# A change to a kernel

A Trainium2 kernel in raw Bass. Each change is traced through the code before it is run; then its result is given, and at the end why.

## The inputs

From the reference program:

~~~python
D_MODEL = 2048
BATCH = 1
SEQ = 1024
DEPTH = 1
D_MIX = D_MODEL
D_HGRN = D_MIX // 2
D_GLA = D_MIX - D_HGRN
HGRN_DK = 128
HGRN_HEADS = D_HGRN // HGRN_DK
HGRN_DV = D_HGRN // HGRN_HEADS
GLA_HEADS = 4
GLA_DK_TOTAL = D_GLA // 2
GLA_DK = GLA_DK_TOTAL // GLA_HEADS
GLA_DV = D_GLA // GLA_HEADS
GLA_GATE_RANK = 16
GLA_GATE_TAU = 16.0
PLE_DIM = 256
CHUNK = 64
EPS = 1e-6
IN_SPLITS = [D_HGRN, D_HGRN, D_HGRN, D_HGRN,
             GLA_DK_TOTAL, GLA_DK_TOTAL, D_GLA, D_GLA,
             GLA_GATE_RANK]
D_IN = sum(IN_SPLITS)
kernel_name = "hgrn2_gla_parallel_heads_ple"
_drawn_inputs = setup_inputs
def setup_inputs(seed: int = 0) -> dict:
    key = jax.random.key(seed)
    ks = jax.random.split(key, 16)
    f32 = jnp.float32
    nrm = lambda k, shape, s: (jax.random.normal(k, shape, f32) * s)
    gain = lambda k, shape: 1.0 + 0.02 * jax.random.normal(k, shape, f32)
    return {
        "x": jax.random.normal(ks[0], (BATCH, SEQ, D_MODEL), f32),
        "p": jax.random.normal(ks[1], (DEPTH, BATCH, SEQ, PLE_DIM), f32),
        "norm_mix_w": gain(ks[2], (DEPTH, D_MODEL)),
        "w_in": nrm(ks[3], (DEPTH, D_MODEL, D_IN), D_MODEL ** -0.5),
        "hgrn_lb": nrm(ks[4], (DEPTH + 1, D_HGRN), 0.1),
        "gla_gate_w2": nrm(ks[5], (DEPTH, GLA_GATE_RANK, GLA_DK_TOTAL), GLA_GATE_RANK ** -0.5),
        "gla_gate_b": nrm(ks[6], (DEPTH, GLA_DK_TOTAL), 0.01),
        "hgrn_norm_w": gain(ks[7], (DEPTH, D_HGRN)),
        "gla_norm_w": gain(ks[8], (DEPTH, D_GLA)),
        "w_out": nrm(ks[9], (DEPTH, D_MIX, D_MODEL), D_MIX ** -0.5),
        "ple_proj": nrm(ks[10], (DEPTH, PLE_DIM, D_MODEL), PLE_DIM ** -0.5),
        "ple_norm_w": gain(ks[11], (DEPTH, D_MODEL)),
        "ple_gate_norm_w": gain(ks[12], (DEPTH, D_MODEL)),
        "ple_gate_w": nrm(ks[13], (DEPTH, D_MODEL, D_MODEL), D_MODEL ** -0.5),
        "ple_gate_b": nrm(ks[14], (DEPTH, D_MODEL), 0.01),
        "final_norm_w": gain(ks[15], (D_MODEL,)),
    }
def setup_inputs(seed=0):
    import zlib
    import numpy as np
    out = dict(_drawn_inputs(seed))
    spreads = {}
    factors = {'norm_mix_w': 3.28,
     'hgrn_lb': 8.0,
     'gla_gate_b': 30.002,
     'hgrn_norm_w': 86.989,
     'gla_norm_w': 91.462,
     'ple_norm_w': 200.0,
     'ple_gate_norm_w': 64.0,
     'ple_gate_b': 200.0,
     'final_norm_w': 20.712}
    for name, (base, spread) in spreads.items():
        noise = np.random.default_rng([zlib.crc32(name.encode()), seed]).standard_normal(out[name].shape)
        drawn = base * np.exp(spread * noise) if base else spread * noise
        out[name] = __import__('jax').numpy.asarray(drawn.astype(out[name].dtype))
    for name, factor in factors.items():
        out[name] = (out[name] * factor).astype(out[name].dtype)
    return out
~~~

## The kernel

This version passes the check below. Parts that the changes do not touch are left out, as marked.

~~~python
from contextlib import ExitStack
import numpy as np
import concourse.bass as bass
from concourse import mybir
F32 = mybir.dt.float32
F32R = mybir.dt.float32r
U8 = mybir.dt.uint8
ALU = mybir.AluOpType
ACT = mybir.ActivationFunctionType
AX = mybir.AxisListType
P = 128
SEQ, D = 1024, 2048
KT = D // P
HALVES = 2
TH = SEQ // HALVES
C = 128
NC_ = TH // C
LEVELS = 7
NH, NG = 8, 4
HEADS = NH + NG
PLE = 256
RANK = 16
# ... lines 23 to 39 left out
HK = KT // 2
# ... lines 41 to 43 left out
OUT_TILES = [(h, c0 + c, 4 * what + c // 2, c % 2)
# ... lines 45 to 80 left out
class Steps:
    def __init__(self, eng, sem, spacer):
        self.eng, self.sem, self.n, self.spacer = eng, sem, 0, spacer
    def mark(self, ins):
        ins.then_inc(self.sem, 1)
        self.n += 1
    def wait(self):
        if self.n:
            self.eng.wait_ge(self.sem, self.n)
    def space(self):
        self.wait()
# ... lines 92 to 98 left out
def build(nc, x_feat, p, slabs, w_glr, w2, vec, lb_rows, masks, restart, ident_d, out, e_scratch, y_scratch, w_sums, t_sums):
    with ExitStack() as ctx:
        def sb(name, shape, dt=F32):
            return ctx.enter_context(nc.sbuf_tensor(name, shape, dt))
        def sem(name):
            return ctx.enter_context(nc.semaphore(name))
        act_hi = sb("act_hi", [P, KT, TH], F32R)
        act_lo = sb("act_lo", [P, KT, TH], F32R)
        feat = sb("feat", [P, KT, TH])
        w_hi = [sb(f"w_hi{i}", [P, 2, 1024], F32R) for i in range(2)]
        w_lo = [sb(f"w_lo{i}", [P, 2, 1024], F32R) for i in range(2)]
        w_raw = [sb(f"w_raw{j}", [P, 1024]) for j in range(2)]
        work = sb("work", [P, 22, TH])
        def unit(i, n=1):
            v = work[:, i:i + n, :]
            return v.rearrange("p n t -> p (n t)")
        state_h = sb("state_h", [P, NH * P])
# ... lines 116 to 125 stand in the diff
        ones = sb("ones", [P, P])
        v_feat = unit(0, 2)
        q_t, k_t, b_t = unit(2), unit(3), unit(4)
        qb, kt = unit(5), unit(6)
        junk = unit(5, 2)
        kt_pos = unit(7)
        v_pos = unit(8, 2)
        on_pos = unit(10, 2)
# ... lines 134 to 154 left out
        x_sq = [unit(4), unit(5), unit(6), unit(16)] + [t[:, i * TH:(i + 1) * TH] for t in (state_h, state_g) for i in range(2)]
        r_x0 = unit(6)
        p_raw = [unit(10, 2), unit(12, 2)]
        mask_f32 = work[:, 17:21, :].rearrange("p n t -> p (n t)")[:, 0:LEVELS * TH // 2]
        glr_raw = work[:, 17:21, :].rearrange("p n t -> p (n t)")[:, 4 * TH - KT * RANK:]
        x1_sq, r_x1 = r_e0[:, :], r_e0[:, :]
        xt_sb = [state_h[:, 0:TH], state_h[:, TH:2 * TH]]
        h_sum = [sq_sum[:, :], state_g[:, 0:TH]]
# ... lines 163 to 177 stand in the diff
        pgn = vecs[:, 16:32]
        head_vec = vecs[:, 32:32 + 3 * HEADS]
        g_vec = vecs[:, 32 + 3 * HEADS:32 + 3 * HEADS + 3 * KT]
        lb_sb = sb("lb_sb", [P, 2, NH])
        lb_t = sb("lb_t", [P, 2, NH])
        hv_now = sb("hv_now", [P, 4])
        hv_rec = sb("hv_rec", [P, 4])
        gv_now = sb("gv_now", [P, 2, 4])
        small = sb("small", [P, 64])
# ... lines 187 to 194 left out
        tr_ps, ms_ps = bank("tr"), bank("ms")
# ... lines 196 to 206 left out
        first_loaded = sem("first_loaded")
        x_loaded = [sem(f"x_loaded{i}") for i in range(4)]
        x_even = sem("x_even")
        x_squared, x_added, xn_ready = sem("x_squared"), sem("x_added"), sem("xn_ready")
        raw_loaded = [sem("raw_loaded0"), sem("raw_loaded1")]
# ... lines 212 to 217 stand in the diff
        copied, summed = sem("copied"), sem("summed")
        t_copied, t_summed = sem("t_copied"), sem("t_summed")
        t_in_loaded = [sem(f"t_in_loaded{i}") for i in range(T_BUFS)]
# ... lines 221 to 226 left out
        hv_ready = sem("hv_ready")
# ... lines 228 to 299 left out
        def _(sp):
            W_OUT = E_SLABS + I_SLABS
            def load_slab(g, half=0):
# ... lines 303 to 312 left out
                    if g >= s_gate(0):
                        row = W_OUT + KT + (g - s_gate(0)) % KT
                    at = [slabs[row, j] for j in range(2)]
# ... lines 316 to 321 stand in the diff
            def store_y(h, R, k0, nb):
                sp.wait_ge(y_ready, R + 2)
                sp.dma_start(y_scratch[h, bass.ds(k0, nb), :, :].rearrange("k p n -> p k n"),
                             y_tiles[:, 0:nb * TH].rearrange("p (k n) -> p k n", k=nb)).then_inc(y_stored, 16)
            def load_y(h, q):
                at = (4 * q + HK) % KT
                sp.dma_start(feat[:, at:at + 4, :], y_scratch[h, 4 * q:4 * q + 4].rearrange("k p n -> p k n")
                             ).then_inc(y_loaded[q], 16)
            for j in range(2):
                sp.wait_ge(w_lo_ready, j + 1)
                sp.dma_start(w_raw[j][:, :], slabs[0, j, :, :]).then_inc(raw_loaded[j], 16)
                sp.dma_start(p_raw[j], p[j]).then_inc(p_loaded[j], 16)
# ... lines 334 to 336 left out
            for dst, src in ((ident[:, :], ident_d), (vecs[:, :], vec)):
                sp.dma_start(dst, src).then_inc(first_loaded, 16)
            for t in range(E_TILES):
                sp.wait_ge(acc_free[t % 2], tile_free(t // 2))
                sp.dma_start(e_scratch[t % 2 * KT + t // 2], e_buf[t % len(e_buf)]).then_inc(e_stored[t % len(e_buf)], 16)
# ... lines 342 to 348 stand in the diff
            load_slab(4)
            for q in range(4):
                sp.wait_ge(act_lo_ready, 4 * q + 4)
                load_x(1, q)
            load_slab(5)
            for h in range(HALVES):
                base = s_in(h)
                if h:
# ... lines 357 to 359 left out
                    sp.wait_ge(act_lo_ready, 2 * KT)
# ... lines 361 to 363 left out
                with sp.Fori(1, NH) as n:
                    for j in range(2, 6):
                        load_slab(n * SLABS_H + (base + j), h)
                    store_y(h, n + (h * HEADS - 1), n - 1, 1)
                for s in range(NH * SLABS_H + 2, NH * SLABS_H + 7):
                    load_slab(base + s)
                    if h and s < NH * SLABS_H + 6:
                        if s == NH * SLABS_H + 2:
# ... lines 372 to 384 stand in the diff
                    sp.wait_ge(xt_used, q - 1)
                sp.dma_start(xt_sb[q % 2], x_feat[h, c]).then_inc(xb_loaded[q % 2], 16)
            def load_e_again(j):
                if j >= len(e_back):
                    sp.wait_ge(e_added, j + 2 - len(e_back))
                sp.dma_start(e_back[j % len(e_back)], e_scratch[j]).then_inc(e_again[j % len(e_back)], 16)
            def load_e(h, c):
                q = h * KT + c
                if q >= 2:
                    sp.wait_ge(e_used, q - 1)
                sp.dma_start(e_in[c % 2], e_scratch[q]).then_inc(e_loaded[c % 2], 16)
            def store_out(h, n):
                sp.wait_ge(f_scaled, h * KT + (n + 1))
                sp.dma_start(out[h, n], (feat, work)[h][:, n, :]).then_inc(out_stored, 16)
# ... lines 399 to 402 left out
            for n in range(OUT_SLABS):
# ... lines 404 to 408 left out
                if n == 5:
                    store_y(1, HALVES * HEADS - 1, 2 * (NG - 1) + NH, 2)
                    sp.wait_ge(copied, HK * 64)
                    sp.wait_ge(summed, HK * 64)
                if n == 7:
                    for u in range(len(e_buf)):
                        sp.wait_ge(e_stored[u], len(range(u, E_TILES, len(e_buf))) * 16)
                for j in E_AT.get(n + 1, ()):
                    load_e_again(j)
                if n == 25:
                    sp.wait_ge(act_lo_ready, fill_no(14, HK - 1))
# ... lines 420 to 431 left out
            for n0, n1, done in ((0, 4, NC_), (4, N_TOK, 2 * NC_)):
                sp.wait_ge(tok_scaled, done)
                sp.dma_start(out[1, n0:n1].rearrange("k p n -> p k n"), work[:, n0:n1, :]).then_inc(out_stored, 16)
            for n in range(N_TOK, KT):
                sp.wait_ge(f_scaled, KT + (n + 1 - N_TOK))
                sp.dma_start(out[1, n], work[:, n, :]).then_inc(out_stored, 16)
            sp.wait_ge(out_stored, (HALVES * KT - N_TOK + 2) * 16)
        @block.gpsimd
        def _(pool):
# ... lines 441 to 486 left out
            def load_t(a, k):
                src = {10: T1, 11: T2, 12: T3, 13: T4, 14: y_scratch[1, HK:KT]}[a]
# ... lines 489 to 514 left out
        def _(pe):
# ... lines 516 to 519 left out
            def slab(g, par, pair, hooks=None, fill=None, frees=False, turned=False):
                hooks = hooks or {}
                pe.wait_ge(acc_free[par], pair + 1)
                for step in range(KT):
# ... lines 524 to 531 left out
                    last = passes(acc[par][:, :], w_hi[par][:, k // 8, cols], w_lo[par][:, k // 8, cols],
# ... lines 533 to 539 left out
            def out_parts(n, hooks):
# ... lines 541 to 543 left out
                for j in range(2):
# ... lines 545 to 550 left out
                    for k in range(HK):
# ... lines 552 to 555 left out
                        last = passes(bank[:, :], w_hi[par][:, j, cols], w_lo[par][:, j, cols],
                                      act_hi[:, place + k, :], act_lo[:, place + k, :],
                                      k == 0, k == HK - 1)
                        if k == HK - 1:
                            last.then_inc(acc_ready, 1)
                        elif n == OUT_SLABS - 1 and j == 1 and k % 2 == 1:
                            last.then_inc(act_free, 1)
                        if j * HK + k in hooks:
                            hooks[j * HK + k]()
            def v_transpose(R, nb, h, pair):
                pe.wait_ge(glrt_ready, h + 1)
                pe.wait_ge(acc_free[nb - 1], tile_free(pair))
                pe.wait_ge(y_ready, R + 1)
                for vb in range(nb):
                    for c in range(NC_):
                        last = nc.tensor.transpose((tr_ps, ms_ps)[vb][:, c * P:(c + 1) * P],
                                                   v_feat[:, vb * TH + c * C:vb * TH + (c + 1) * C], ident[:, :])
                last.then_inc(vtr_ready, 1)
            def k_transpose(R):
                pe.wait_ge(kt_ready, R + 1)
                pe.wait_ge(v_ready, R + 1)
                for c in range(NC_):
                    last = nc.tensor.transpose(tr_ps[:, c * P:(c + 1) * P], kt[:, c * C:(c + 1) * C], ident[:, :])
                last.then_inc(kttr_ready, 1)
                pe.wait_ge(qk_ready, R + 1)
                for c in range(NC_):
                    last = nc.tensor.matmul(ms_ps[:, c:c + 1], qk[:, c * C:(c + 1) * C], ones[:, 0:1],
                                            start=True, stop=True)
                last.then_inc(dgps_ready, 1)
            def so_view(nb, c):
                return so_ps[(c * nb) // NC_][:, (c * nb) % NC_ * P:((c * nb) % NC_ + nb) * P]
            def state_update(R, nb, h):
                pe.wait_ge(ktpos_ready, R + 1)
                pe.wait_ge(o_copied, R + 1)
                for c in range(NC_ - h):
                    last = nc.tensor.matmul(so_view(nb, c), kt_pos[:, c * P:(c + 1) * P],
                                            v_pos[:, c * nb * P:(c + 1) * nb * P], start=True, stop=True)
                last.then_inc(su_ready, 1)
            def level(R, l):
# ... lines 595 to 597 left out
                for c in range(2):
                    queries = x_lv[l % 3][:, 2 * C:4 * C].rearrange("p (b n) -> p b n", b=2)
                    scores = lv_ps[l % 2][:, 0:2 * C].rearrange("p (b n) -> p b n", b=2)
                    last = nc.tensor.matmul(scores[:, :, c * half:(c + 1) * half], x_lv[l % 3][:, c * C:(c + 1) * C],
                                            queries[:, :, c * half:(c + 1) * half], start=True, stop=True)
                last.then_inc(lv_ready, 1)
            def readout(R, nb, h):
# ... lines 605 to 607 left out
                for c in range(NC_):
                    nc.tensor.matmul(so_view(nb, c), attn[:, c * C:(c + 1) * C],
                                     v_pos[:, c * nb * P:(c + 1) * nb * P], start=True, stop=h == 0 and c == 0)
                    if h or c:
                        last = nc.tensor.matmul(so_view(nb, c), qb[:, c * C:(c + 1) * C],
                                                s_in_t[:, c * nb * P:(c + 1) * nb * P], start=False, stop=True)
                last.then_inc(o_ready, 1)
            def o_transpose(R, nb, logit_no=None, glr_half=None):
# ... lines 616 to 618 left out
                if glr_half is not None:
                    pe.wait_ge(glrt_ready, glr_half + 1)
                for vb in range(nb):
                    for c in range(NC_):
                        last = nc.tensor.transpose((tr_ps, ms_ps)[vb][:, c * P:(c + 1) * P],
                                                   on_pos[:, (c * nb + vb) * P:(c * nb + vb + 1) * P], ident[:, :])
                last.then_inc(ontr_ready, 1)
# ... lines 626 to 632 stand in the diff
            def glr_product(h):
                pe.wait_ge(glrw_ready, 1)
                if h:
                    pe.wait_ge(dg_ready, h * HEADS)
                for k in range(KT):
# ... lines 638 to 643 stand in the diff
            def rec_hooks(R, nb, h):
                return [{7: lambda: k_transpose(R), 15: lambda: state_update(R, nb, h)},
                        levels(R, ((2, 0), (6, 1), (10, 2), (14, 3))),
                        levels(R, ((2, 4), (6, 5), (10, 6)))]
            def hgrn_iteration(h, n, rec_nb, first=False):
                r0 = h * HEADS + n
                R = r0 - 1
                hooks = [{}, {}, {}, {}]
                if rec_nb:
                    rec_h = 0 if first else h
                    hooks = rec_hooks(R, rec_nb, rec_h) + [{1: lambda: readout(R, rec_nb, rec_h)}]
# ... lines 655 to 660 stand in the diff
                    slab(n * SLABS_H + (s_in(h) + j), j % 2, n * 2 + (pair + j // 2), hooks[j],
                         fill=h if first and j == 0 else None)
            def gla_iteration(h, m, rec_nb, frees=False):
                r0 = h * HEADS + (m + NH)
                R = r0 - 1
                hooks = rec_hooks(R, rec_nb, h) + [
                    {1: lambda: gate_logits(r0, m), 7: lambda: readout(R, rec_nb, h)},
                    {13: lambda: o_transpose(R, rec_nb, m * 3 + (sp_no(h, 3 * NH) + 2))}, {}]
# ... lines 669 to 678 left out
            for t in range(E_TILES):
# ... lines 680 to 682 left out
                for k in range(2):
# ... lines 684 to 690 left out
                    last = passes(acc[h][:, :], w_hi[es][:, k, cols], w_lo[es][:, k, cols],
                                  act_hi[:, a, :], act_lo[:, a, :], k == 0, k == 1)
                last.then_inc(acc_ready, 1)
                if t == 15:
                    row_sums(ROWS_X[0], x_added, KT, sq_sum[:, :])
            pe.wait_ge(first_loaded, 16 * 2)
# ... lines 697 to 730 left out
            for c in range(NC_):
                for n in range(4, N_TOK):
                    last = nc.tensor.transpose(tok_block(c)[1][:, (n - 4) * P:(n - 3) * P], tile(1, n)[:, c * C:(c + 1) * C], ident[:, :])
            last.then_inc(tok_ready, 1)
            pe.wait_ge(g2_ready, 2 * KT - 1)
            for c in range(NC_):
                last = nc.tensor.matmul(ms_ps[:, c:c + 1], g_sum[1][:, c * C:(c + 1) * C], ones[:, 0:1], start=True, stop=True)
            last.then_inc(rows_ready, 1)
            pe.wait_ge(g2_sq, 2 * KT)
            for c in range(NC_):
                last = nc.tensor.matmul(f_bc[:, c:c + 1], t1[:, c * C:(c + 1) * C], ones[:, 0:1], start=True, stop=True)
# ... lines 742 to 744 left out
            for c in range(NC_):
                last = nc.tensor.matmul(f_bc[:, c * C:(c + 1) * C], ones[:, :], f_diag[:, c * C:(c + 1) * C], start=True, stop=True)
            last.then_inc(fbc_ready, 1)
        @block.scalar
        def _(act):
            st = Steps(act, act_steps, lambda: nc.scalar.copy(act_dummy[:, :], vecs[:, 0:1]))
            A = nc.scalar.activation
# ... lines 752 to 778 left out
            def fill_high(a, k):
# ... lines 780 to 809 left out
                place, src, scale = act_place(a, k), fill_src(a, k), fill_scale(a, k)
                if scale is None:
                    nc.scalar.copy(act_hi[:, place, :], src).then_inc(act_hi_ready, 1)
                else:
                    A(act_hi[:, place, :], src, ACT.Copy, scale=scale).then_inc(act_hi_ready, 1)
# ... lines 815 to 819 left out
            def x1_square(k):
                act.wait_ge(x_added, k + KT)
                A(x1_sq, feat[:, bass.ds(k, 1), :].rearrange("p o n -> p (o n)"), ACT.Square).then_inc(x_squared, 1)
# ... lines 823 to 830 left out
            def k_copy(R):
                act.wait_ge(kttr_ready, R + 1)
                nc.scalar.copy(kt_pos, tr_ps[:, :]).then_inc(ktpos_ready, 1)
                act.wait_ge(dgps_ready, R + 1)
                nc.scalar.copy(diag, ms_ps[:, 0:NC_]).then_inc(dg_ready, 1)
# ... lines 836 to 838 left out
            def v_copy(R, nb):
                act.wait_ge(vtr_ready, R + 1)
                v = v_pos[:, 0:NC_ * nb * P].rearrange("p (c b n) -> p c b n", b=nb, n=P)
                for vb in range(nb):
                    ins = nc.scalar.copy(v[:, :, vb, :], (tr_ps, ms_ps)[vb][:, :].rearrange("p (c n) -> p c n", n=P))
                    ins.then_inc(v_ready, 1) if vb == nb - 1 else st.mark(ins)
            def o_rsqrt(R):
                act.wait_ge(ovar_ready, R + 1)
                st.mark(A(o_tmp, o_var, ACT.Ln))
                st.wait()
                A(o_r, o_tmp, ACT.Exp, scale=-0.5).then_inc(oy0_ready, 1)
            def o_squares(R, nb):
                act.wait_ge(o_copied, R + 2)
                for c in range(NC_):
                    ins = A(junk[:, c * nb * P:(c + 1) * nb * P], on_pos[:, c * nb * P:(c + 1) * nb * P],
                            ACT.Square, accum_out=o_ss[:, c:c + 1])
                    ins.then_inc(oss_ready, 1) if c == NC_ - 1 else st.mark(ins)
                o_rsqrt(R)
            def f_gate(h, n):
                softplus(n * 3 + sp_no(h, 0), acc[1][:, :], acc_ready, tile_done(n * SLABS_H + t_of(s_in(h) + 1)))
                sigmoid(n * 3 + sp_no(h, 0))
                act.wait_ge(f_ready, h * NH + (n + 1))
# ... lines 861 to 867 stand in the diff
                s = n * SLABS_H + s_in(h)
                sg = n * 3 + sp_no(h, 0)
                if first:
# ... lines 871 to 888 left out
                for l in (4, 5):
                    rec_level(R, l)
                if first:
# ... lines 892 to 897 stand in the diff
                    x1_square(n * 2 - 2)
                o_squares(R, 2 if first else 1)
                softplus(sg + 1, acc[0][:, :], acc_ready, tile_done(t_of(s + 2)))
                sigmoid(sg + 1)
                v_copy(r0, 1)
                if h == 0:
                    x1_square(n * 2 - 1)
            def gla_iteration(h, m, rec_nb, fill=None):
                r0 = h * HEADS + (m + NH)
# ... lines 907 to 927 left out
                act.wait_ge(hv_ready, r0 + 1)
# ... lines 929 to 944 left out
            for h in range(HALVES):
                split_weights(0, 0, (h,))
                act.wait_ge(p_loaded[h], 16)
                for k in range(2):
                    nc.scalar.copy(act_hi[:, E_SPLIT + 2 * h + k, :], p_raw[h][:, k * TH:(k + 1) * TH]).then_inc(p_hi, 1)
            for t in range(E_TILES):
# ... lines 951 to 954 left out
                nc.scalar.copy(e_buf[u], acc[t % 2][:, :]).then_inc(acc_free[t % 2], 1)
# ... lines 956 to 965 left out
                if t == 17:
                    row_rsqrt(ROWS_X[0], r_x0, sq_sum[:, :])
                    act.wait_ge(first_loaded, 16 * 2)
# ... lines 969 to 975 left out
            nc.scalar.copy(glr_w[:, :, 0:RANK], glr_raw.rearrange("p (k n) -> p k n", n=RANK)
# ... lines 977 to 981 left out
                act.wait_ge(e_stored[u], len(range(u, E_TILES, len(e_buf))) * 16)
            split_weights(base + 2, 0)
# ... lines 984 to 989 stand in the diff
            sigmoid(sp_no(0, 1))
            v_copy(0, 1)
# ... lines 992 to 1015 left out
            def out_copy(n, j):
# ... lines 1017 to 1019 left out
                if what == P1:
                    act.wait_ge(act_lo_ready, fill_no(2, c))
                    dst = feat[:, HK + c, :]
                else:
                    act.wait_ge(y_stored, HALVES * HEADS * 16 + 16)
                    dst = work[:, HK + c, :]
                u = out_place(n, j)
                nc.scalar.copy(dst, out_banks[u][:, :]).then_inc(out_free[u], 1)
# ... lines 1028 to 1138 left out
        def _(vec_e):
# ... lines 1140 to 1160 left out
            def fill_low(a, k):
                vec_e.wait_ge(act_hi_ready, fill_no(a, k))
                place, src, scale = act_place(a, k), fill_src(a, k), fill_scale(a, k)
# ... lines 1164 to 1199 left out
            def level_arg(R, l):
# ... lines 1201 to 1203 left out
                v.tensor_tensor(level_queries(x, s), upper_tokens(b_t, s), mid, ALU.subtract).then_inc(lv_arg, 1)
# ... lines 1205 to 1210 left out
            def mask_level(R, l):
# ... lines 1212 to 1214 left out
                st.wait()
# ... lines 1216 to 1223 left out
            def state_chain(R, nb, state, h):
# ... lines 1225 to 1229 left out
                for c in range(NC_ - h):
                    st.wait()
                    dst = s_in_t[:, (c + 1) * w:(c + 2) * w] if c < NC_ - 1 else state
                    ps = so_ps[(c * nb) // NC_][:, (c * nb) % NC_ * P:((c * nb) % NC_ + nb) * P]
                    if h or c:
                        ins = v.scalar_tensor_tensor(out=dst, in0=s_in_t[:, c * w:(c + 1) * w], scalar=e_last[:, c:c + 1],
                                                     in1=ps, op0=ALU.mult, op1=ALU.add)
                    else:
                        ins = v.tensor_copy(dst, ps)
                    st.mark(ins) if c < NC_ - 1 - h else ins.then_inc(s_ready, 1)
            def o_copy(R, nb):
# ... lines 1241 to 1244 left out
                for c in range(NC_):
                    ps = so_ps[(c * nb) // NC_][:, (c * nb) % NC_ * P:((c * nb) % NC_ + nb) * P]
                    ins = v.scalar_tensor_tensor(out=on_pos[:, c * w:(c + 1) * w], in0=v_pos[:, c * w:(c + 1) * w],
                                                 scalar=diag[:, c:c + 1], in1=ps, op0=ALU.mult, op1=ALU.add)
                    st.mark(ins) if c < NC_ - 1 else ins.then_inc(o_copied, 1)
            def o_norm(R, nb):
# ... lines 1251 to 1255 left out
                st.wait()
                for c in range(NC_):
                    ins = v.tensor_scalar(on_pos[:, c * w:(c + 1) * w], on_pos[:, c * w:(c + 1) * w],
                                          o_r[:, c:c + 1], None, ALU.mult)
                    st.mark(ins) if c < NC_ - 1 else ins.then_inc(on_ready, 1)
            def y_out(R, nb):
                norm_col = 2 if nb == 1 else 1
                vec_e.wait_ge(ontr_ready, R + 1)
                for vb in range(nb):
                    ins = v.scalar_tensor_tensor(out=y_tiles[:, vb * TH:(vb + 1) * TH], in0=(tr_ps, ms_ps)[vb][:, :],
                                                 scalar=hv_rec[:, norm_col + vb:norm_col + vb + 1],
                                                 in1=zs[:, vb * TH:(vb + 1) * TH], op0=ALU.mult, op1=ALU.mult)
                    st.mark(ins) if vb < nb - 1 else ins.then_inc(y_ready, 1)
            def head_constants(r0, r, w2_m=None):
                st.wait()
# ... lines 1271 to 1278 stand in the diff
                log_sigmoid(no, acc[1][:, :])
                vec_e.wait_ge(sig_ready, n * 3 + (sig_no(h, 0) + 1))
                v.tensor_scalar(t2, t2, hv_now[:, 1:2], hv_now[:, 0:1], ALU.mult, ALU.add).then_inc(acc_free[1], 1)
                vec_e.wait_ge(acc_free[1], tile_free(pair))
                st.mark(v.tensor_scalar(k_t, t2, -1.0, 1.0, ALU.mult, ALU.add))
                st.wait()
# ... lines 1285 to 1317 left out
            def hgrn_iteration(h, n, rec_nb=1):
                r0 = h * HEADS + n
                R = r0 - 1
                s = n * SLABS_H + s_in(h)
                head_constants(r0, n)
                zb = rec_nb - 1
                rec_first(R, n * 3 + sp_no(h, -1), n * 3 + sig_no(h, -1), zs[:, zb * TH:(zb + 1) * TH], s + 1,
                          fill=1 if rec_nb == 2 else None)
                state_chain(R, rec_nb, state_h[:, bass.ds((n - 1) * P, P)] if rec_nb == 1
                            else state_g[:, (NG - 1) * 2 * P:NG * 2 * P], 0 if rec_nb == 2 else h)
                low_weights(s + 2, 0)
                for l in range(LEVELS - 2):
                    next_level(R, l)
                low_weights(s + 3, 1)
                vec_e.wait_ge(hv_ready, r0 + 1)
                f_gate(h, n)
# ... lines 1334 to 1339 stand in the diff
                    x_add(n * 2 + (KT - 2), x1_sq)
                o_norm(R, rec_nb)
                q_gate(h, n)
                y_out(R, rec_nb)
                rec_begin(r0)
                if h == 0:
                    x_add(n * 2 + (KT - 1), x1_sq)
            def gla_iteration(h, m, rec_nb, fill=None):
                r0 = h * HEADS + (m + NH)
                R = r0 - 1
# ... lines 1350 to 1356 stand in the diff
                            else state_g[:, bass.ds((m - 1) * 2 * P, 2 * P)], h)
                low_weights(s + 2, 0)
                for l in range(LEVELS - 2):
# ... lines 1360 to 1368 left out
                vec_e.wait_ge(hv_ready, r0 + 1)
                vec_e.wait_ge(sp_ready, sg + 1)
                st.mark(v.tensor_scalar(t2, ms_ps[:, :], hv_now[:, 0:1], 0.0, ALU.add, ALU.min))
                st.wait()
                v.tensor_tensor(t2, t2, t1, ALU.subtract).then_inc(ls_ready, 1)
                vec_e.wait_ge(ls_ready, sg + 2)
                running_sums()
                st.wait()
# ... lines 1377 to 1406 left out
            def constants():
# ... lines 1408 to 1411 left out
                v.tensor_tensor(glr_w[:, :, RANK:2 * RANK], glr_raw.rearrange("p (k n) -> p k n", n=RANK),
                                glr_w[:, :, 0:RANK].bitcast(F32), ALU.subtract).then_inc(glrw_ready, 1)
                st.mark(v.tensor_tensor(lb_t[:, 0, :], lb_sb[:, 0, :], lb_sb[:, 1, :], ALU.max))
                st.wait()
                st.mark(v.tensor_tensor(lb_t[:, 1, :], lb_sb[:, 1, :], lb_t[:, 0, :], ALU.subtract))
                st.wait()
                v.tensor_tensor(lb_t[:, 0, :], lb_sb[:, 0, :], lb_t[:, 0, :], ALU.subtract).then_inc(lb_arg, 1)
                vec_e.wait_ge(lb_exp, 1)
                st.mark(v.tensor_tensor(lb_sb[:, 0, :], lb_t[:, 0, :], lb_t[:, 1, :], ALU.add))
                st.wait()
                st.mark(v.reciprocal(lb_sb[:, 1, :], lb_sb[:, 0, :]))
                st.wait()
                hvec = head_vec.rearrange("p (r n) -> p r n", n=3)
                st.mark(v.tensor_tensor(hvec[:, 0:NH, 0], lb_t[:, 0, :], lb_sb[:, 1, :], ALU.mult))
# ... lines 1426 to 1431 stand in the diff
            st.mark(v.tensor_copy(glr_all[:, KT * 2 * RANK:], ones[:, 0:P - 2 * RANK]))
            for h in range(HALVES):
                low_weights(0, 0, (h,))
                for k in range(2):
                    vec_e.wait_ge(p_hi, 2 * h + (k + 1))
                    a = E_SPLIT + 2 * h + k
                    v.tensor_tensor(act_lo[:, a, :], p_raw[h][:, k * TH:(k + 1) * TH],
                                    act_hi[:, a, :].bitcast(F32), ALU.subtract).then_inc(p_lo, 1)
            st.wait()
# ... lines 1441 to 1457 left out
            hgrn_norm = head_vec.rearrange("p (r n) -> p r n", n=3)[:, 0:NH, 2:3]
            constants()
            st.mark(v.memset(attn, 0.0))
            st.mark(v.tensor_scalar(gla_norm, gla_norm, -1.0, None, ALU.mult))
            head_constants(0, 0)
            low_weights(s_in(0) + 2, 0)
            low_weights(s_in(0) + 3, 1)
# ... lines 1465 to 1470 stand in the diff
            st.fresh()
            for h in range(HALVES):
                if h:
                    st.wait()
# ... lines 1475 to 1488 left out
            def x_part(q):
# ... lines 1490 to 1493 left out
                st.wait()
                if q < 8 or q >= 24:
                    ins = v.tensor_tensor(tile(h, c), feat[:, HK + c, :] if q < 8 else tile(h, c), xt_sb[q % 2], ALU.add)
                else:
                    ins = v.tensor_tensor(tile(h, c), xt_sb[q % 2], tile(h, c), ALU.subtract)
                ins.then_inc(xt_used, 1)
            def out_part(n, j):
# ... lines 1501 to 1507 left out
                if what == P6:
                    vec_e.wait_ge(out_free[out_place(n - 4, j)], out_done(n - 4))
                    v.tensor_tensor(feat[:, HK + c, :], feat[:, HK + c, :], ps, ALU.subtract).then_inc(free, 1)
# ... lines 1511 to 1514 left out
                dst = tile(OUT_TILES[q][0], OUT_TILES[q][1])
                vec_e.wait_ge(xt_used, q + 1)
                if what == P7:
                    v.tensor_tensor(feat[:, HK + c, :], feat[:, HK + c, :], ps, ALU.add).then_inc(u3_ready, 1)
                    vec_e.wait_ge(u3_ready, c + 1)
                    v.tensor_tensor(dst, dst, feat[:, HK + c, :], ALU.subtract).then_inc(free, 1)
                else:
                    v.tensor_tensor(dst, dst, ps, ALU.add if what == P3 else ALU.subtract).then_inc(free, 1)
# ... lines 1523 to 1669 left out
            st.wait()
            v.tensor_tensor(g_t, acc[1][:, :], r_h[1], ALU.mult).then_inc(g_arg, 1)
            vec_e.wait_ge(sp_ready, gate_sp(1, c) + 1)
            vec_e.wait_ge(g_arg, 2 * KT)
            v.scalar_tensor_tensor(out=t2, in0=g_t, scalar=gv[:, 3:4], in1=t1, op0=ALU.min, op1=ALU.subtract).then_inc(ls_ready, 1)
# ... lines 1675 to 1677 left out
            st.wait()
# ... lines 1679 to 1683 left out
            st.wait()
# ... lines 1685 to 1690 left out
            for u in range(NC_):
                ins = v.tensor_scalar(f_diag[:, u * C:(u + 1) * C], ident[:, :], f_tok[:, u:u + 1], None, ALU.mult)
                st.mark(ins) if u < NC_ - 1 else ins.then_inc(diag_ready, 1)
            vec_e.wait_ge(fbc_ready, 1)
            st.wait()
# ... lines 1696 to 1707 left out
def kernel(**inputs):
# ... lines 1709 to 1726 left out
    vec = np.concatenate([by_tile(a["norm_mix_w"][0]), by_tile(a["ple_gate_norm_w"][0]),
                          head_vec.reshape(P, -1), g_vec.reshape(P, -1)], axis=1)
    restart = np.ones((P, TH), np.float32)
    restart[:, 0:2 * C:C] = 0.0
    restart[:, 3 * C - 1::C] = 0.0
    x_kept = in_positions(a["x"].reshape(HALVES, TH, D))
    arrays = {
        "x_feat": x_kept.reshape(HALVES, TH, KT, P).transpose(0, 2, 3, 1),
# ... lines 1735 to 1741 stand in the diff
        "restart": restart,
        "ident": np.eye(P, dtype=np.float32),
    }
    arrays = {k: np.ascontiguousarray(v) for k, v in arrays.items()}
# ... lines 1746 to 1749 left out
    y_scratch = nc.dram_tensor("y_scratch", (HALVES, KT, P, TH), F32, kind="Internal").ap()
# ... lines 1751 to 1757 left out
~~~

## The check

Each version is built for the chip and then run in the instruction-level simulator with its race detector on. The run must end, and the outputs must be finite and agree with the reference within bounds. A version can fail by a data race, a semaphore race, a deadlock, NaN or inf, wrong values, a read of memory that it has not written, or a refusal by the build. The simulator fills memory that was never written with NaN and refuses most reads of bytes that still belong to an earlier tile. The race detector takes semaphore waits and drains, with what follows from them, as order. Queue order serves between TensorE's matmuls and transposes, except in the row-tile case below; on another engine it does not order a compute instruction's write after an earlier compute instruction's read, whatever the distance. It also counts as data races, when nothing orders them, two engines on one PSUM bank and 32-partition quadrant, reads included; two matmuls from different row tiles of one tiling mode into one bank and quadrant; and two Pool instructions in which different Q7 cores both read or both write the same 16 partitions, the cores being counted from each operand's start partition. A wait on an engine's compute instruction covers its earlier compute instructions. Most reads of SBUF or PSUM bytes last written under another tensor's name are refused, padding included.

## Change 1, to the kernel above

~~~diff
--- before.py
+++ after.py
@@ -116,10 +116,11 @@
         state_g = sb("state_g", [P, NG * 2 * P])
         sq_sum = sb("sq_sum", [P, TH])
         r_e0 = sb("r_e", [P, TH])
-        glr_t = sb("glr_t", [P, TH])
+        glr_r, glr_t0 = sb("glr_r", [P, TH], F32R), sb("glr_t", [P, TH])
+        glr_t = glr_t0[:, :]
         x_lv2 = sb("x_lv2", [P, TH])
-        w2_sb = sb("w2_sb", [P, NG * P])
-        w2_now = sb("w2_now", [P, P])
+        w2_raw = sb("w2_raw", [P, P])
+        w2_now = sb("w2_now", [P, P], F32R)
         restart_sb = sb("restart_sb", [P, TH])
         mask_sb = sb("mask_sb", [P, LEVELS, TH // 2], U8)
         ident = sb("ident", [P, P])
@@ -163,15 +164,16 @@
         g_sum = h_sum
         e_sum = [state_g[:, TH:2 * TH], x_lv2[:, :]]
         r_e = [r_e0[:, :], restart_sb[:, :]]
-        r_h = [glr_t[:, :], state_h[:, 0:TH]]
-        f_r = [state_h[:, TH:2 * TH], glr_t[:, :]]
+        r_h = [glr_t, state_h[:, 0:TH]]
+        f_r = [state_h[:, TH:2 * TH], glr_t]
         e_in = [unit(16), unit(19)]
         e_back = [unit(20), unit(21), unit(18), r_e0[:, :]]
-        t_in = [w2_sb[:, :], glr_t[:, :], unit(16), unit(19)]
+        t_in = [restart_sb[:, :], glr_t, unit(16), unit(19)]
         g_t, g_m = unit(20), unit(21)
         def tile(h, c):
             return (feat if h == 0 else work)[:, bass.ds(c, 1), :].rearrange("p o n -> p (o n)")
         glr_all = sb("glr_all", [P, KT * 2 * RANK + P - 2 * RANK], F32R)
+        spread = sb("spread", [2 * RANK, P])
         glr_w = glr_all[:, 0:KT * 2 * RANK].rearrange("p (k n) -> p k n", n=2 * RANK)
         vecs = sb("vecs", [P, 32 + 3 * HEADS + 3 * KT])
         nmix = vecs[:, 0:16]
@@ -212,6 +214,8 @@
         w_hi_ready, w_lo_ready = sem("w_hi_ready"), sem("w_lo_ready")
         act_hi_ready, act_lo_ready = sem("act_hi_ready"), sem("act_lo_ready")
         glr_ready, glrt_ready, glrw_hi = sem("glr_ready"), sem("glrt_ready"), sem("glrw_hi")
+        glrt_copied, glr_spread, glrt_hi = sem("glrt_copied"), sem("glr_spread"), sem("glrt_hi")
+        spread_ready, w2_loaded = sem("spread_ready"), sem("w2_loaded")
         glrw_ready = sem("glrw_ready")
         act_free = sem("act_free")
         xt_used, u3_ready = sem("xt_used"), sem("u3_ready")
@@ -316,6 +320,10 @@
                 for j in range(2):
                     sp.wait_ge(w_lo_ready, g * 2 + (j + 1))
                     sp.dma_start(w_raw[j][:, :], at[j]).then_inc(raw_loaded[j], 16)
+            def load_w2(h, m):
+                sp.wait_ge(hv_ready, m + (h * HEADS + NH + 1))
+                sp.dma_start(w2_raw[:, :], w2[bass.ds(m + 1, 1), :, :].rearrange("o p n -> (o p) n") if not isinstance(m, int)
+                             else w2[(m + 1) % NG]).then_inc(w2_loaded, 16)
             def load_x(h, q):
                 sp.dma_start(feat[:, 4 * q:4 * q + 4, :], x_feat[h, 4 * q:4 * q + 4].rearrange("k p n -> p k n")
                              ).then_inc(x_loaded[q], 16)
@@ -342,7 +350,7 @@
                 if t in (13, 20):
                     load_slab(2 if t == 13 else 3)
                 if t == 24:
-                    for dst, src in ((lb_sb[:, :, :], lb_rows), (w2_sb[0:2 * RANK, :], w2),
+                    for dst, src in ((lb_sb[:, :, :], lb_rows), (w2_raw[:, :], w2[0]),
                                      (mask_f32, masks), (restart_sb[:, :], restart)):
                         sp.dma_start(dst, src).then_inc(const_loaded, 16)
                     sp.dma_start(glr_raw, w_glr).then_inc(glrw_loaded, 16)
@@ -372,13 +380,18 @@
                             sp.wait_ge(y_stored, HEADS * 16 + 16)
                         load_y(0, s - (NH * SLABS_H + 2))
                 store_y(h, h * HEADS + (NH - 1), NH - 1, 1)
+                load_w2(h, 0)
                 with sp.Fori(1, NG - 1) as m:
                     for j in range(1, 7):
                         load_slab(m * SLABS_G + (base + NH * SLABS_H + j), h)
+                        if j == 2:
+                            load_w2(h, m)
                     store_y(h, m + (h * HEADS + NH - 1), m * 2 + (NH - 2), 2)
                 for s in range(I_SLABS - 5, I_SLABS + 1):
                     load_slab(base + s)
                 store_y(h, h * HEADS + (HEADS - 2), 2 * NG + NH - 4, 2)
+                if h == 0:
+                    load_w2(h, NG - 1)
             def load_x_tile(q):
                 h, c = OUT_TILES[q][0:2]
                 if q >= 2:
@@ -626,7 +639,7 @@
             def gate_logits(R, m):
                 pe.wait_ge(dg_ready, R)
                 pe.wait_ge(hv_ready, R + 1)
-                nc.tensor.matmul(ms_ps[:, :], w2_now[0:2 * RANK, :], glr_t[0:2 * RANK, :],
+                nc.tensor.matmul(ms_ps[:, :], w2_now[:, :], glr_r[:, :],
                                  start=True, stop=True).then_inc(logit_ready, 1)
             def levels(R, ls):
                 return {k: (lambda l=l: level(R, l)) for k, l in ls}
@@ -638,6 +651,10 @@
                     nc.tensor.matmul(ms_ps[:, :], glr_all[:, k * 2 * RANK:k * 2 * RANK + P], act_lo[:, k, :], start=(k == 0), stop=False)
                     last = nc.tensor.matmul(ms_ps[:, :], glr_all[:, k * 2 * RANK:k * 2 * RANK + P], act_hi[:, k, :], start=False, stop=(k == KT - 1))
                 last.then_inc(glr_ready, 1)
+            def glr_copies(h):
+                pe.wait_ge(spread_ready, P // (2 * RANK))
+                pe.wait_ge(glrt_copied, h + 1)
+                nc.tensor.matmul(ms_ps[:, :], spread[:, :], glr_t[0:2 * RANK, :], start=True, stop=True).then_inc(glr_spread, 1)
             def row_sums(no, added, count, total):
                 pe.wait_ge(added, count)
                 nc.tensor.matmul(rows_ps[no][:, :], ones[:, :], total, start=True, stop=True).then_inc(rows_ready, 1)
@@ -655,6 +672,7 @@
                     hooks[3][11] = lambda: o_transpose(R, rec_nb, glr_half=h if first else None)
                 if first:
                     hooks[1][15] = lambda: glr_product(h)
+                    hooks[2][13] = lambda: glr_copies(h)
                 pair = t_of(s_in(h)) // 2
                 hooks[3][15] = lambda: v_transpose(r0, 1, h, n * 2 + pair)
                 for j in range(SLABS_H):
@@ -861,7 +879,10 @@
                 A(t2, t2, ACT.Ln).then_inc(g_ready, 1)
             def glr_copy(h):
                 act.wait_ge(glr_ready, h + 1)
-                nc.scalar.copy(glr_t[0:2 * RANK, :], ms_ps[0:2 * RANK, :]).then_inc(glrt_ready, 1)
+                nc.scalar.copy(glr_t[0:2 * RANK, :], ms_ps[0:2 * RANK, :]).then_inc(glrt_copied, 1)
+            def glr_high(h):
+                act.wait_ge(glr_spread, h + 1)
+                nc.scalar.copy(glr_r[:, :], ms_ps[:, :]).then_inc(glrt_hi, 1)
             def hgrn_iteration(h, n, first=False):
                 r0 = h * HEADS + n
                 R = r0 - 1
@@ -892,6 +913,8 @@
                     glr_copy(h)
                 split_weights(s + 3, 1)
                 rec_level(R, 6)
+                if first:
+                    glr_high(h)
                 f_gate(h, n)
                 split_weights(s + 4, 0)
                 if h == 0:
@@ -984,6 +1007,7 @@
             v_copy_feat(t_of(base), 0, 0)
             glr_copy(0)
             split_weights(base + 3, 1)
+            glr_high(0)
             f_gate(0, 0)
             split_weights(base + 4, 0)
             softplus(sp_no(0, 1), acc[0][:, :], acc_ready, tile_done(t_of(base + 2)))
@@ -1271,8 +1295,18 @@
                 st.mark(v.tensor_copy(hv_rec[:, 0:3], hv_now[:, 0:3]))
                 st.wait()
                 if w2_m is not None:
-                    st.mark(v.tensor_copy(w2_now[0:2 * RANK, :], w2_sb[0:2 * RANK, bass.ds(w2_m * P, P)]))
+                    if not isinstance(w2_m, int) or w2_m > 0:
+                        vec_e.wait_ge(w2_loaded, w2_m * 16)
+                    st.mark(v.tensor_copy(w2_now[:, :], w2_raw[:, :]))
+                    st.wait()
+                    low = slice(P // 2, P)
+                    st.mark(v.tensor_tensor(w2_now[low, :], w2_raw[low, :], w2_now[low, :].bitcast(F32), ALU.subtract))
                 v.tensor_copy(hv_now[:, 0:3], head_vec[:, bass.ds(r * 3, 3)]).then_inc(hv_ready, 1)
+            def glr_low(h):
+                vec_e.wait_ge(glrt_hi, h + 1)
+                for rows in (slice(32, 64), slice(96, 128)):
+                    ins = v.tensor_tensor(glr_r[rows, :], ms_ps[rows, :], glr_r[rows, :].bitcast(F32), ALU.subtract)
+                    st.mark(ins) if rows.start == 32 else ins.then_inc(glrt_ready, 1)
             def f_gate(h, n):
                 no = n * 3 + sp_no(h, 0)
                 pair = n * 2 + t_of(s_in(h)) // 2
@@ -1334,6 +1368,8 @@
                 mask_level(R, LEVELS - 2)
                 decay_sum(h, n)
                 mask_level(R, LEVELS - 1)
+                if rec_nb == 2:
+                    glr_low(h)
                 low_weights(s + 4, 0)
                 o_copy(R, rec_nb)
                 if h == 0:
@@ -1350,7 +1386,7 @@
                 s = m * SLABS_G + (s_in(h) + NH * SLABS_H)
                 pair = m * 3 + t_of(s_in(h) + NH * SLABS_H) // 2
                 sg, sig = m * 3 + sp_no(h, 3 * NH), m * 2 + sig_no(h, 3 * NH)
-                head_constants(r0, m + NH, m)
+                head_constants(r0, m + NH, m + h * NG)
                 zb = rec_nb - 1
                 rec_first(R, sg - 1, sig - 1, zs[:, zb * TH:(zb + 1) * TH], s + 1)
                 state_chain(R, rec_nb, state_h[:, (NH - 1) * P:NH * P] if rec_nb == 1
@@ -1426,6 +1462,9 @@
                 st.wait()
                 st.mark(v.tensor_scalar(hvec[:, 0:NH, 1], hvec[:, 0:NH, 0], -1.0, 1.0, ALU.mult, ALU.add))
                 st.mark(v.memset(hv_now[:, :], 0.0))
+                vec_e.wait_ge(first_loaded, 16 * 2)
+                for u in range(P // (2 * RANK)):
+                    v.tensor_copy(spread[:, u * 2 * RANK:(u + 1) * 2 * RANK], ident[0:2 * RANK, 0:2 * RANK]).then_inc(spread_ready, 1)
             st.mark(v.memset(sq_sum[:, :], 0.0))
             v.memset(ones[:, :], 1.0).then_inc(const_ready, 1)
             vec_e.wait_ge(const_ready, 1)
@@ -1465,6 +1504,7 @@
             vec_e.wait_ge(hv_ready, 1)
             f_gate(0, 0)
             decay_sum(0, 0)
+            glr_low(0)
             low_weights(s_in(0) + 4, 0)
             q_gate(0, 0)
             rec_begin(0)
@@ -1735,7 +1775,7 @@
         "p": in_positions(a["p"].reshape(HALVES, TH, PLE)).reshape(HALVES, TH, 2, P).transpose(0, 3, 2, 1).reshape(HALVES, P, 2 * TH),
         "slabs": slabs,
         "w_glr": w_in[:, -RANK:].reshape(KT, P, RANK).transpose(1, 0, 2).reshape(P, KT * RANK),
-        "w2": np.concatenate([a["gla_gate_w2"][0]] * 2, axis=0),
+        "w2": np.concatenate([a["gla_gate_w2"][0].reshape(RANK, NG, P).transpose(1, 0, 2)] * 8, axis=1),
         "vec": vec,
         "lb_rows": a["hgrn_lb"].reshape(2, NH, P).transpose(2, 0, 1),
         "masks": level_masks(),
~~~

### Trace

1. Inventory, in diff order.
 - Buffers: `glr_r` (F32R) is added; `w2_sb` becomes `w2_raw` [P,P]; `w2_now` becomes F32R; `t_in[0]` moves to `restart_sb`; `spread` [32,P] is added.
 - Semaphores: five are added.
 - SP: `load_w2` is added. The constant load reads `w2[0]`, and later heads are streamed.
 - PE: `gate_logits` contracts 128 rows of F32R. `glr_copies` runs at hook [2][13] and writes `ms_ps`.
 - ACT: `glr_copy` signals `glrt_copied`, and `glr_high` is added.
 - DVE: the `w2_now` split, `glr_low`, the `spread` build and the `w2_m` index `m + h * NG`.
 - Host: `w2` becomes (4,128,128).

2. Algebra. The host takes (16,512) to (16,4,128), transposes it to (4,16,128) and concatenates eight copies to (4,128,128). `spread` is four 32-wide identities, so `ms_ps` row r is `glr_t` row r%32: w_hi products in rows 0-15 and w_lo products in 16-31. `glr_r` is high in 0-31 and 64-95, and low in 32-63 and 96-127. `w2_now` is high in 0-63 and low in 64-127. The four blocks give hi·hi, hi·lo, lo·hi and lo·lo, and each block adds both weight parts. This is the full product, once.

3. Are the streamed heads the right ones? The constant load brings w2[0]. `load_w2(0,0)` brings w2[1]. `Fori(1, NG - 1)` has trips m=1,2, as the y rows 8 and 10 confirm beside the tail's 12, and brings w2[2] and w2[3]. `load_w2(0,3)` brings w2[(3+1)%4]=w2[0]. `w2_loaded` is then 64. In half 0, heads m=0,1,2,3 wait for nothing, 16, 32, 48. In half 1, m=0 waits for 4*16=64, then 80, 96, 112. The half-1 loads at m=0,1,2 give those last three. Indices and counts match.

4. Can a load overwrite `w2_raw` under its reader? `load_w2(h,m)` waits for `hv_ready` at m+12h+9. Head r0=12h+8+m raises it to r0+1, the same number, on the DVE copy issued after both w2 operations. A wait on that copy covers the earlier instructions. Each reader waits for the previous load, so two loads never share a partial count of `w2_loaded`. Closed. The first load's cover is the unchanged count of four transfers on `const_loaded`; its wait is in left-out lines of `constants`.

5. Can SP stall the loop? `load_w2(h,0)` follows the store of head 7, whose y comes from DVE's GLA iteration 0, after `hv_ready` 9. No wait ahead of it is for work of iteration 1. For m=1, the load stands after `load_slab` j=2, whose waits are on low splits of iteration m, and its `hv_ready` 10 was raised at that iteration's head. Iteration 2 needs 32, which that load gives. The tail load for half 0 waits for 12, raised at the start of GLA 3. No cycle.

6. Does ordering on the `ms_ps` bank hold? PE writes the product and ACT copies it under `glr_ready`. PE waits for `glrt_copied` before the spread matmul. ACT reads after `glr_spread`. DVE reads after `glrt_hi`. The next PE writers, `o_transpose` with nb=2 and `v_transpose`, wait for `glrt_ready` at h+1, now raised by the second `glr_low` instruction, which covers the first. The K=32 spread matmul is separated from the K=128 matmuls on both sides by these waits. Closed.

7. Deadlock in half 0: ACT runs `glr_copy(0)`, splits base+3, then waits in `glr_high(0)`. PE reaches step 13 of slab 2 on acc[0], freed by the v copy, with weights base+2 already split. It needs no f_gate result. DVE does low base+3, then waits in f_gate for ACT, which goes on after the spread. `glr_low(0)` precedes the v_transpose that needs it. Closed.

8. Deadlock in half 1: `glr_high` follows `rec_level(R, 6)`, while PE's `glr_copies` follows level 6. Level 6 uses `lv_ps[0]` and `x_lv[0]`, whose earlier users are levels 4 and 3. DVE masks those before f_gate. Mask 5 comes after f_gate, but level 6 shares neither buffer with it. Level's exact wait lines are left out; the buffer rotation does not require mask 5. `glr_low(1)` stands before `o_copy`, and the PE `o_transpose` comes later. It moves.

9. Other hazards. In half 1, ACT rewrites `glr_r`, which earlier `gate_logits` read. ACT's wait on `glr_spread` 2 is on a later PE instruction and covers them. DVE's low rewrites follow `glrt_hi`. `glr_t` is rewritten in half 1 after `glr_spread` 1 was seen. `w2_now` high is read back only after `st.wait()`, and PE reads behind `hv_ready`.

10. Operand rules: `glr_low` starts at partitions 32 and 96 with one PSUM input; the w2 subtraction starts both SBUF inputs at 64. Both new F32R matmul operands are written as F32R, high by a copy. `spread` is filled after `first_loaded` 32 by four increments, and PE waits for 4. All 128 rows of `glr_r` and `w2_now` are written before reading.

11. Space in bytes per partition. Printed tensors before: 98304 for activations and feat, 32768 + 8192 weights, 45056 work, 8192 states, 8192 for four [P,TH], 2560 w2, 2048 restart, 1792 mask, 1024 ident and ones, 2432 glr, 464 vecs, 448 small ones. Sum 211472. The change adds 2048 + 512 + 512 and drops 2048, net 1024: 212496. About 208 KiB is about 212,800, leaving about 300 for tensors in left-out lines. Tight, but the printed lines fit.

12. Is `restart_sb` free as `t_in[0]`? It was the scan mask, and it is also `r_e[1]`. The scan's last use is in GLA 3 of half 1, while the T sums are read back in the output phase. `r_e[1]` needs all second-half e squares. `e_back[3]` is `r_e0`, which shows the r_e results come late, and SP tests fill 14 at n=25. The waits of `load_t` and the write of `r_e[1]` are left out, so their order is not decided here.

13. Weighing: no fault is established by printed lines. The riskiest new access is the reuse of `ms_ps` by the spread product, closed by `pe.wait_ge(glrt_copied, h + 1)` and the `glrt_ready` waits. The residual doubts are the unseen lifetimes of `restart_sb` and the narrow space. The forecast is a pass.

Verdict before the run: it passes the check (chance of passing: 72 in 100).

### Result

The version passed the check. It also gave the right result on a Trainium2 chip.

## Why change 1 passed

A near version was refused by the build:

~~~text
AssertionError: matmul: the stationary operand (lhsT) lowers to [[512, 128], [0, 4], [1, 32]], which must be a [K, M] pattern with exactly one free dimension (got 3 dims including the partition dim); slice or rearrange lhsT so its free dims merge (the compiler back end: "RHS AP can only have one free dimension")
  line 666, in hgrn_iteration: slab(n * SLABS_H + (s_in(h) + j), j % 2, n * 2 + (pair + j // 2), hooks[j],
  line 544, in slab: hooks[step]()
  line 662, in <lambda>: hooks[1][15] = lambda: glr_product(h)
  line 643, in glr_product: nc.tensor.matmul(ms_ps[:, :], glr_columns(k), act_lo[:, k, :], start=(k == 0), stop=False)
~~~

From that version to this one (the hunks that bear on the fault; 12 others are left out):

~~~diff
--- before.py
+++ after.py
@@ -169,13 +169,11 @@
         e_in = [unit(16), unit(19)]
         e_back = [unit(20), unit(21), unit(18), r_e0[:, :]]
-        t_in = [w2_sb[:, :], glr_t, unit(16), unit(19)]
+        t_in = [restart_sb[:, :], glr_t, unit(16), unit(19)]
         g_t, g_m = unit(20), unit(21)
         def tile(h, c):
             return (feat if h == 0 else work)[:, bass.ds(c, 1), :].rearrange("p o n -> p (o n)")
-        glr_all = sb("glr_all", [P, KT * 2 * RANK], F32R)
-        glr_w = glr_all[:, :].rearrange("p (k n) -> p k n", n=2 * RANK)
-        def glr_columns(k):
-            t = glr_all[:, k * 2 * RANK:(k + 1) * 2 * RANK]
-            return bass.AP(t.tensor, t.offset, [t.ap[0], [0, P // (2 * RANK)], [1, 2 * RANK]])
+        glr_all = sb("glr_all", [P, KT * 2 * RANK + P - 2 * RANK], F32R)
+        spread = sb("spread", [2 * RANK, P])
+        glr_w = glr_all[:, 0:KT * 2 * RANK].rearrange("p (k n) -> p k n", n=2 * RANK)
         vecs = sb("vecs", [P, 32 + 3 * HEADS + 3 * KT])
         nmix = vecs[:, 0:16]
@@ -217,5 +215,6 @@
         act_hi_ready, act_lo_ready = sem("act_hi_ready"), sem("act_lo_ready")
         glr_ready, glrt_ready, glrw_hi = sem("glr_ready"), sem("glrt_ready"), sem("glrw_hi")
-        glrt_hi = sem("glrt_hi")
+        glrt_copied, glr_spread, glrt_hi = sem("glrt_copied"), sem("glr_spread"), sem("glrt_hi")
+        spread_ready, w2_loaded = sem("spread_ready"), sem("w2_loaded")
         glrw_ready = sem("glrw_ready")
         act_free = sem("act_free")
@@ -641,7 +649,11 @@
                     pe.wait_ge(dg_ready, h * HEADS)
                 for k in range(KT):
-                    nc.tensor.matmul(ms_ps[:, :], glr_columns(k), act_lo[:, k, :], start=(k == 0), stop=False)
-                    last = nc.tensor.matmul(ms_ps[:, :], glr_columns(k), act_hi[:, k, :], start=False, stop=(k == KT - 1))
+                    nc.tensor.matmul(ms_ps[:, :], glr_all[:, k * 2 * RANK:k * 2 * RANK + P], act_lo[:, k, :], start=(k == 0), stop=False)
+                    last = nc.tensor.matmul(ms_ps[:, :], glr_all[:, k * 2 * RANK:k * 2 * RANK + P], act_hi[:, k, :], start=False, stop=(k == KT - 1))
                 last.then_inc(glr_ready, 1)
+            def glr_copies(h):
+                pe.wait_ge(spread_ready, P // (2 * RANK))
+                pe.wait_ge(glrt_copied, h + 1)
+                nc.tensor.matmul(ms_ps[:, :], spread[:, :], glr_t[0:2 * RANK, :], start=True, stop=True).then_inc(glr_spread, 1)
             def row_sums(no, added, count, total):
                 pe.wait_ge(added, count)
@@ -661,4 +673,5 @@
                 if first:
                     hooks[1][15] = lambda: glr_product(h)
+                    hooks[2][13] = lambda: glr_copies(h)
                 pair = t_of(s_in(h)) // 2
                 hooks[3][15] = lambda: v_transpose(r0, 1, h, n * 2 + pair)
@@ -867,4 +880,7 @@
             def glr_copy(h):
                 act.wait_ge(glr_ready, h + 1)
+                nc.scalar.copy(glr_t[0:2 * RANK, :], ms_ps[0:2 * RANK, :]).then_inc(glrt_copied, 1)
+            def glr_high(h):
+                act.wait_ge(glr_spread, h + 1)
                 nc.scalar.copy(glr_r[:, :], ms_ps[:, :]).then_inc(glrt_hi, 1)
             def hgrn_iteration(h, n, first=False):
@@ -1442,7 +1463,11 @@
                 st.mark(v.tensor_scalar(hvec[:, 0:NH, 1], hvec[:, 0:NH, 0], -1.0, 1.0, ALU.mult, ALU.add))
                 st.mark(v.memset(hv_now[:, :], 0.0))
+                vec_e.wait_ge(first_loaded, 16 * 2)
+                for u in range(P // (2 * RANK)):
+                    v.tensor_copy(spread[:, u * 2 * RANK:(u + 1) * 2 * RANK], ident[0:2 * RANK, 0:2 * RANK]).then_inc(spread_ready, 1)
             st.mark(v.memset(sq_sum[:, :], 0.0))
             v.memset(ones[:, :], 1.0).then_inc(const_ready, 1)
             vec_e.wait_ge(const_ready, 1)
+            st.mark(v.tensor_copy(glr_all[:, KT * 2 * RANK:], ones[:, 0:P - 2 * RANK]))
             for h in range(HALVES):
                 low_weights(0, 0, (h,))
~~~

The change needs the 32 rate rows four times over, so that one matmul can contract 128 rows of `glr_r` with `w2_now`. The near version made the copies in the stationary operand: `glr_columns(k)` had a zero-step dimension, `[[512, 128], [0, 4], [1, 32]]`. The build refused it at `glr_product`, and its message gives the rule: lhsT must have exactly one free dimension.

This version keeps the plain slice `glr_all[:, k * 2 * RANK:k * 2 * RANK + P]`. It makes the copies afterwards with `nc.tensor.matmul(ms_ps[:, :], spread[:, :], glr_t[0:2 * RANK, :], start=True, stop=True)`, where `spread` is four written 32-wide identities and a plain [32, 128] operand.

That adds a second use of `ms_ps`. The code orders it: PE waits for `glrt_copied` before overwriting the product, ACT waits for `glr_spread`, DVE waits for `glrt_hi`, and the transposes wait for `glrt_ready`, now raised by the second `glr_low` subtraction. `w2_raw` is reloaded only after the `hv_ready` count of its reader, and each reader after the first waits for `w2_m * 16`. Values, races and space are covered by the pass and the right result on the chip.

The trace in hindsight. The forecast was right. Steps 2 and 6 decided it: the four blocks give the full product, and the `ms_ps` handoffs are ordered. Step 10 checked rounding, start partitions and writers, but did not test the one-free-dimension rule that refused the near version.

Step 6 is false in "separated from the K=128 matmuls on both sides by these waits": that holds for the uses of `ms_ps`; slab matmuls into `acc` stand around the hook with no such wait, in another bank. The step is also wrong to name `v_transpose` as a next writer of `ms_ps`: it is called with nb=1 there and writes only `tr_ps`. In half 0 the next writer is the column-sum matmul in `k_transpose`, which PE issues after the `glrt_ready` wait of that `v_transpose`, so the order holds.

Step 11 recounts: 211472 + 1024 = 212496, leaving about 300 of about 212,800. Steps 4, 8, 11 and 12 rest partly on left-out lines. The pass settles that the tensors fit and that reuse of `restart_sb` as `t_in[0]` causes no fault the check detects.

To carry over. When a change replicates rows for a wider contraction, check that the stationary operand still has exactly one free dimension; if the copies go through an extra matmul into a reused bank, trace each wait from the old reader to the next writer.
